# FFN down-projection: Winograd left-hand sums formed as activations appear, spilled to DRAM and streamed back, with a new weight-block loader

A Trainium2 kernel in Tile, reviewed for correctness before it was run.

## The reference

~~~python
import jax, jax.numpy as jnp
from jax import lax
import numpy as np
D_MODEL = 1024
BATCH = 1
SEQ = 1024
DEPTH = 1
POOL_WIDTH = 512
POOL_WINDOWS = (2, 4, 8, 16)
N_POOL_GROUPS = len(POOL_WINDOWS)
POOL_GROUP = POOL_WIDTH // N_POOL_GROUPS
N_Q_HEADS = 8
N_KV_HEADS = 2
HEAD_DIM = 64
Q_GROUP = N_Q_HEADS // N_KV_HEADS
Q_WIDTH = N_Q_HEADS * HEAD_DIM
KV_WIDTH = N_KV_HEADS * HEAD_DIM
WINDOW = 128
BLOCK = 128
N_BRANCHES = 2
IN_WIDTH = POOL_WIDTH + Q_WIDTH + 2 * KV_WIDTH + N_BRANCHES * D_MODEL
D_FF = ((8 * D_MODEL + 3 * 256 - 1) // (3 * 256)) * 256
EPS = 1e-6
kernel_name = "hybrid_pool_swa_gated_encoder"
def rms_norm(x, gain):
    xf = x.astype(jnp.float32)
    y = xf * lax.rsqrt(jnp.mean(xf * xf, axis=-1, keepdims=True) + EPS)
    return (y * gain.astype(jnp.float32)).astype(x.dtype)
def alibi_slopes():
    h = jnp.arange(1, N_Q_HEADS + 1, dtype=jnp.float32)
    return jnp.exp2(-8.0 * h / N_Q_HEADS)
def multiscale_pool(z, w_group, scale):
    B, S, _ = z.shape
    zf = z.astype(jnp.float32)
    cs = jnp.pad(jnp.cumsum(zf, axis=1), ((0, 0), (1, 0), (0, 0)))
    t = jnp.arange(S)
    outs = []
    for g, w in enumerate(POOL_WINDOWS):
        sl = slice(g * POOL_GROUP, (g + 1) * POOL_GROUP)
        lo = jnp.clip(t - w // 2, 0, S)
        hi = jnp.clip(t + w // 2, 0, S)
        csg = cs[..., sl]
        count = (hi - lo).astype(jnp.float32)[None, :, None]
        mean = (csg[:, hi] - csg[:, lo]) / count
        outs.append(mean - zf[..., sl])
    d = jnp.stack(outs, axis=2).astype(z.dtype)
    y = jnp.einsum("bsgc,gcd->bsgd", d, w_group).reshape(B, S, POOL_WIDTH)
    return y * scale
def band_blocks(t, nb):
    B = t.shape[0]
    t = jnp.pad(t, ((0, 0), (BLOCK, BLOCK), (0, 0), (0, 0)))
    t = t.reshape(B, nb + 2, BLOCK, N_KV_HEADS, HEAD_DIM)
    return jnp.concatenate([t[:, :-2], t[:, 1:-1], t[:, 2:]], axis=2)
def windowed_gqa(q, k, v, sink):
    B, S, _ = q.shape
    nb = S // BLOCK
    qb = (q * (HEAD_DIM ** -0.5)).reshape(B, nb, BLOCK, N_KV_HEADS, Q_GROUP, HEAD_DIM)
    kb = band_blocks(k.reshape(B, S, N_KV_HEADS, HEAD_DIM), nb)
    vb = band_blocks(v.reshape(B, S, N_KV_HEADS, HEAD_DIM), nb)
    scores = jnp.einsum("bnqhgd,bnkhd->bnhgqk", qb, kb).astype(jnp.float32)
    a = jnp.arange(BLOCK)[:, None]
    c = jnp.arange(3 * BLOCK)[None, :]
    absdist = jnp.abs(a - c + BLOCK)
    kpos = (jnp.arange(nb)[:, None] - 1) * BLOCK + jnp.arange(3 * BLOCK)[None, :]
    kvalid = (kpos >= 0) & (kpos < S)
    mask = (absdist <= WINDOW)[None, :, :] & kvalid[:, None, :]
    slopes = alibi_slopes().reshape(N_KV_HEADS, Q_GROUP)[:, :, None, None]
    scores = scores - slopes * absdist.astype(jnp.float32)
    scores = jnp.where(mask[None, :, None, None, :, :], scores, -jnp.inf)
    sink_l = sink.astype(jnp.float32).reshape(N_KV_HEADS, Q_GROUP)[:, :, None, None]
    m = jnp.maximum(jnp.max(scores, axis=-1, keepdims=True), sink_l)
    p = jnp.exp(scores - m)
    denom = jnp.sum(p, axis=-1, keepdims=True) + jnp.exp(sink_l - m)
    p = (p / denom).astype(v.dtype)
    out = jnp.einsum("bnhgqk,bnkhd->bnqhgd", p, vb)
    return out.reshape(B, S, Q_WIDTH)
def setup_inputs(seed: int = 0) -> dict:
    key = jax.random.key(seed)
    ks = jax.random.split(key, 16)
    f32 = jnp.float32
    def dense(k, shape, fan_in):
        return jax.random.normal(k, shape, f32) * (fan_in ** -0.5)
    def gain(k, shape):
        return 1.0 + 0.05 * jax.random.normal(k, shape, f32)
    return {
        "x": jax.random.normal(ks[0], (BATCH, SEQ, D_MODEL), f32),
        "norm_mix": gain(ks[1], (DEPTH, D_MODEL)),
        "w_in": dense(ks[2], (DEPTH, D_MODEL, IN_WIDTH), D_MODEL),
        "w_pool_group": dense(ks[3], (DEPTH, N_POOL_GROUPS, POOL_GROUP, POOL_GROUP), POOL_GROUP),
        "pool_scale": gain(ks[4], (DEPTH, POOL_WIDTH)),
        "sink": 0.5 * jax.random.normal(ks[5], (DEPTH, N_Q_HEADS), f32),
        "w_pool_branch": dense(ks[6], (DEPTH, POOL_WIDTH, D_MODEL), POOL_WIDTH),
        "w_attn_branch": dense(ks[7], (DEPTH, Q_WIDTH, D_MODEL), Q_WIDTH),
        "w_out": dense(ks[8], (DEPTH, D_MODEL, D_MODEL), D_MODEL),
        "norm_ffn": gain(ks[9], (DEPTH, D_MODEL)),
        "w_ffn_gate": dense(ks[10], (DEPTH, D_MODEL, D_FF), D_MODEL),
        "w_ffn_up": dense(ks[11], (DEPTH, D_MODEL, D_FF), D_MODEL),
        "w_ffn_down": dense(ks[12], (DEPTH, D_FF, D_MODEL), D_FF),
        "norm_final": gain(ks[13], (D_MODEL,)),
    }
def reference(x, norm_mix, w_in, w_pool_group, pool_scale, sink, w_pool_branch,
              w_attn_branch, w_out, norm_ffn, w_ffn_gate, w_ffn_up, w_ffn_down, norm_final):
    splits = [POOL_WIDTH,
              POOL_WIDTH + Q_WIDTH,
              POOL_WIDTH + Q_WIDTH + KV_WIDTH,
              POOL_WIDTH + Q_WIDTH + 2 * KV_WIDTH,
              POOL_WIDTH + Q_WIDTH + 2 * KV_WIDTH + D_MODEL]
    h = x
    for l in range(DEPTH):
        u = rms_norm(h, norm_mix[l])
        proj = u @ w_in[l]
        z_pool, q, k, v, g_pool, g_attn = jnp.split(proj, splits, axis=-1)
        y_pool = multiscale_pool(z_pool, w_pool_group[l], pool_scale[l]) @ w_pool_branch[l]
        y_attn = windowed_gqa(q, k, v, sink[l]) @ w_attn_branch[l]
        merged = jax.nn.sigmoid(g_pool) * y_pool + jax.nn.sigmoid(g_attn) * y_attn
        h = h + merged @ w_out[l]
        u = rms_norm(h, norm_ffn[l])
        h = h + (jax.nn.silu(u @ w_ffn_gate[l]) * (u @ w_ffn_up[l])) @ w_ffn_down[l]
    return rms_norm(h, norm_final)
_drawn_inputs = setup_inputs
def setup_inputs(seed=0):
    import zlib
    import numpy as np
    out = dict(_drawn_inputs(seed))
    spreads = {}
    factors = {'sink': 8.0}
    for name, (base, spread) in spreads.items():
        noise = np.random.default_rng([zlib.crc32(name.encode()), seed]).standard_normal(out[name].shape)
        drawn = base * np.exp(spread * noise) if base else spread * noise
        out[name] = __import__('jax').numpy.asarray(drawn.astype(out[name].dtype))
    for name, factor in factors.items():
        out[name] = (out[name] * factor).astype(out[name].dtype)
    return out
~~~

## The kernel before

This version passed the check below.

Parts that the change does not touch are left out, as marked.

~~~python
from contextlib import ExitStack, contextmanager
import concourse.bass as bass
import concourse.tile as tile
from concourse import mybir
from concourse.masks import make_identity
from concourse._compat import with_exitstack
F32 = mybir.dt.float32
F32R = mybir.dt.float32r
I32 = mybir.dt.int32
AF = mybir.ActivationFunctionType
ALU = mybir.AluOpType
P = 128
S = 1024
D = 1024
KT = D // P
NT = S // P
HALF = 512
POOL_WINDOWS = (2, 4, 8, 16)
NH = 8
HD = 64
FF = 2816
NF = FF // P
EPS = 1e-6
NEG = -3.0e38
C_Q = 512
C_K = 1024
C_V = 1152
C_G = 1280
PAD = 8
SPILL = 14
TAIL = 3
STEPS = (0, 0, 1, 1, 1, 1, 1, 1, 2, 0, 1, 1, 1, 1, 2, 2, 1, 2, 2)
LAG = 3
P_AT = 1
BIAS_AT = 5
U2_BUFS = 3
F_POOL = 1
LO_POOL = (0, 1)
P_POOL = ((0, 2), (1, 0))
WO_POOL = {'P1': 1, 'P2': 4, 'P5': 3, 'P7': 2, 'P6': 4, 'P3': 0, 'P4': 4}
AB_POOL = 0
Q_POOL = ((1, 0), (0, 1))
Q_AT = (5, 8)
P6_POOL = (0, 1, 0)
P3_TAIL = 1
P4_TAIL = 1
LAST = (0, 3)
POOL_HEADS = (1, 3)
@with_exitstack
def encoder_kernel(ctx, tc, x, norm_mix, w_in, w_pool_group, pool_scale, sink, w_pool_branch,
                   w_attn_branch, w_out, norm_ffn, w_ffn_gate, w_ffn_up, w_ffn_down, norm_final, out):
    nc = tc.nc
    x, out = x[0], out[0]
    w_in, w_out = w_in[0], w_out[0]
    w_pb, w_ab = w_pool_branch[0], w_attn_branch[0]
    w_g, w_u, w_d = w_ffn_gate[0], w_ffn_up[0], w_ffn_down[0]
    const = ctx.enter_context(tc.tile_pool(name="const", bufs=1))
    wpool = ctx.enter_context(tc.tile_pool(name="wpool", bufs=1))
    psum = ctx.enter_context(tc.tile_pool(name="psum", bufs=8, space=bass.MemoryType.PSUM))
    dram = ctx.enter_context(tc.tile_pool(name="dram", bufs=1, space=bass.MemoryType.DRAM))
    h_dram = dram.tile([S, D], F32, name="h_dram")
    g_dram = dram.tile([2 * D, S], F32, name="g_dram")
    act_dram = dram.tile([SPILL * P, S], F32, name="act_dram")
    q_dram = dram.tile([2 * P, S], F32, name="q_dram")
    a_dram = dram.tile([512, S], F32, name="a_dram")
    p_dram = dram.tile([512, S], F32, name="p_dram")
    def bank(name="b"):
        return psum.tile([P, 512], F32, tag="b", name=name)
    def as32(t):
        return t.bitcast(F32)
    def split(src, hi, lo, scale=None, eng=None):
        if scale is None:
            ins = nc.scalar.copy(out=hi, in_=src)
            (eng or nc.vector).tensor_tensor(out=lo, in0=src, in1=as32(hi), op=ALU.subtract)
        else:
            ins = nc.scalar.activation(out=hi, in_=src, func=AF.Copy, scale=scale)
            nc.vector.scalar_tensor_tensor(out=lo, in0=src, scalar=scale, in1=as32(hi),
                                           op0=ALU.mult, op1=ALU.subtract)
        return ins.ins
    specs, ready = [], []
    state = {"used": 0}
    def raw_tile():
        return wpool.tile([P, 1024], F32, tag="raw", bufs=4, name="raw")
    def load_cols(w, k0, c0, width=256):
        raw = raw_tile()[:, :4 * width].rearrange("p (k c) -> p k c", c=width)
        nc.sync.dma_start(out=raw, in_=w[k0 * P:(k0 + 4) * P, c0:c0 + width].rearrange("(k p) c -> p k c", p=P))
        return raw
    def split_chunk(src, eng=None):
        hi = wpool.tile([P, 512], F32R, tag="whi", bufs=4, name="whi")
        lo = wpool.tile([P, 512], F32R, tag="wlo", bufs=4, name="wlo")
        if len(src.shape) == 3:
            split(src, hi.rearrange("p (k c) -> p k c", c=P), lo.rearrange("p (k c) -> p k c", c=P), eng=eng)
        else:
            split(src, hi, lo, eng=eng)
        return hi, lo
    def ahead(n):
        for _ in range(n):
            if len(ready) < len(specs):
                ready.append(specs[len(ready)]())
    def weights():
        i = state["used"]
        if i == len(ready):
            ahead(1)
        state["used"] = i + 1
        got, ready[i] = ready[i], None
        return got
    ORDER = ("P1", "P2", "P5", "P6", "P7", "P3", "P4")
    A_OF = {"P1": "A11", "P2": "A12", "P3": "S4", "P4": "A22", "P5": "S1", "P6": "S2", "P7": "S3"}
    BANK = {"P1": "Z", "P2": "Z", "P5": "X", "P3": "X", "P7": "Y", "P4": "Y", "P6": "W"}
    blocks = {}
    def block_weights(w, c0, unit, prod, kind, eng):
        if (prod == "P2" and kind != "whole") or (prod == "P1" and kind == "early"):
            return split_chunk(load_cols(w, 0 if prod == "P1" else 4, c0, P), eng)
        if prod == ("P5" if kind == "early" else "P1"):
            both = [load_cols(w, 4 * i, c0) for i in range(2)]
            blocks[unit] = [[both[i][:, :, s * P:(s + 1) * P] for s in range(2)] for i in range(2)]
        (b11, b12), (b21, b22) = blocks[unit]
        def less(out, x0, x1):
            nc.gpsimd.tensor_tensor(out=out, in0=x0, in1=x1, op=ALU.subtract)
            return out
        if prod == "P1":
            return split_chunk(b11)
        if prod == "P2":
            return split_chunk(b21)
        if prod == "P5":
            return split_chunk(less(b11, b12, b11))
        if prod == "P6":
            return split_chunk(less(b11, b22, b11))
        if prod == "P7":
            return split_chunk(less(b12, b22, b12))
        if prod == "P3":
            return split_chunk(b22)
        return split_chunk(less(b21, b21, b11))
    def queue_products(sequence, columns, kinds, eng_of=lambda unit: None):
        for unit, prod in sequence:
            specs.append(lambda unit=unit, prod=prod: block_weights(
                *columns(unit), unit, prod, kinds.get(unit, "whole"), eng_of(unit)))
    psb, sb = {}, {}
    def product(unit, prod, combos, tile_of, dest, result, cols=slice(0, HALF), w=None):
        wh, wl = w or weights()
        key = (unit, BANK[prod])
        opening = prod not in ("P2", "P3", "P4")
        if opening and key not in psb:
            psb[key] = bank(BANK[prod])
        ps = psb[key][:, cols]
        hi, lo = combos[A_OF[prod]]
        for k in range(4):
            c = slice(k * P, (k + 1) * P)
            for i, (wt, at) in enumerate(((wh, hi), (wh, lo), (wl, hi))):
                nc.tensor.matmul(ps, wt[:, c], at[:, k, cols], start=opening and k == 0 and i == 0,
                                 stop=k == 3 and i == 2, skip_group_check=not opening)
        add = dict(op=ALU.add)
        if prod == "P1":
            if (unit, "s1") not in sb:
                sb[unit, "s1"] = tile_of("s1", unit)
            nc.scalar.copy(out=sb[unit, "s1"][:, cols], in_=ps)
        elif prod == "P2":
            if cols.stop == HALF:
                result(unit, 0, 0, psb[key])
        elif prod == "P5":
            sb[unit, "s5"] = tile_of("s5", unit)
            nc.scalar.copy(out=sb[unit, "s5"], in_=ps)
        elif prod == "P6":
            nc.vector.tensor_tensor(out=sb[unit, "s1"], in0=ps, in1=sb[unit, "s1"], **add)
        elif prod == "P7":
            t = tile_of("t3", unit)
            nc.vector.tensor_tensor(out=t, in0=ps, in1=sb[unit, "s1"], **add)
            out = dest(unit, 1, 1) or t
            nc.gpsimd.tensor_tensor(out=out, in0=t, in1=sb[unit, "s5"], **add)
            result(unit, 1, 1, out)
        elif prod == "P3":
            out = dest(unit, 0, 1) or sb[unit, "s5"]
            nc.vector.tensor_tensor(out=out, in0=ps, in1=sb[unit, "s1"], **add)
            result(unit, 0, 1, out)
        else:
            out = dest(unit, 1, 0) or sb[unit, "s1"]
            nc.vector.tensor_tensor(out=out, in0=ps, in1=sb[unit, "s1"], **add)
            result(unit, 1, 0, out)
    def mm3(ps, wh, wl, xh, xl, first, last):
# ... lines 180 to 182 left out
    warm = const.tile([P, 1], F32, name="warm")
    nc.vector.memset(warm, 0.0)
    nc.scalar.activation(out=warm, in_=warm, func=AF.Square)
    mhalf = const.tile([P, 1], F32, name="mhalf")
    nc.gpsimd.memset(mhalf, -0.5)
    gain = const.tile([P, D], F32, name="gain_mix", tag="gain", bufs=1)
    ident = const.tile([P, P], F32, name="ident")
    make_identity(nc, ident)
    sink_b = const.tile([P, NH], F32, name="sink_b")
    nsink = const.tile([P, NH], F32, name="nsink")
    psc = const.tile([P, 4], F32, name="psc")
    def rstd_of(ssq, pool):
        ms = pool.tile([P, 1], F32, tag="ms", bufs=2, name="ms")
        nc.vector.tensor_scalar(out=ms, in0=ssq, scalar1=1.0 / D, scalar2=EPS, op0=ALU.mult, op1=ALU.add)
        rstd = pool.tile([P, 1], F32, tag="rstd", bufs=2, name="rstd")
        nc.gpsimd.tensor_tensor(out=rstd, in0=ms, in1=mhalf, op=ALU.pow)
        return rstd
    def transposed(src, emit):
        for b in range(2):
# ... lines 202 to 205 left out
            emit(b, ps.rearrange("p (k c) -> p k c", c=P))
    def half_of(half):
        return slice(half * HALF, (half + 1) * HALF)
    UNITS = {("g", i): C_G + 2 * i * P for i in range(8)}
    UNITS.update({"z01": 0, "z23": 2 * P, "kv": C_K, "q01": C_Q, "q23": C_Q + 2 * P})
    early_units = [("g", i) for i in range(4)]
    deferred = ["q23", ("g", 6), ("g", 7)]
    kinds = {u: "early" for u in early_units}
    kinds.update({u: "deferred" for u in deferred})
    sequence = [(u, p) for i in range(2) for p in ORDER[:2] for u in early_units[2 * i:2 * i + 2]]
    sequence += [(u, p) for p in ORDER[2:] for u in early_units[:2]]
    sequence += [(u, p) for u in early_units[2:] for p in ORDER[2:]]
    for u in ("z01", "z23", ("g", 4), ("g", 5), "kv", "q01"):
        sequence += [(u, p) for p in ORDER]
    sequence += [(u, p) for u in deferred for p in ORDER if p != "P2"]
    sequence += [(u, "P2") for u in deferred[1:] + deferred[:1]]
    queue_products(sequence, lambda u: (w_in, UNITS[u]), kinds,
                   lambda u: nc.gpsimd if u in early_units[:2] else None)
    big = tc.alloc_tile_pool(name="big", bufs=2, side="right")
    u_rest = tc.alloc_tile_pool(name="u_rest", bufs=1, side="right")
    combos = {}
    a1 = [big.tile([P, 8, HALF], F32R, tag="big", name="a1") for _ in range(2)]
    for i, name in enumerate(("A11", "A12")):
        combos[name] = tuple(t[:, 4 * i:4 * i + 4] for t in a1)
    for name in ("S1", "S2", "S3", "S4", "A22"):
        combos[name] = tuple(u_rest.tile([P, 4, HALF], F32R, name="%s_%s" % (name, p)) for p in ("hi", "lo"))
    st = tc.alloc_tile_pool(name="st", bufs=1, side="right")
    later, smp_pool, sigmoids = [], [], []
    def in_tile(tag, unit):
        if tag == "c11" and smp_pool:
            return smp_pool[0].tile([P, HALF], F32, tag="ptl", bufs=3, name="c11")
        pool = const if tag == "c11" else st if tag == "s1" else later[0]
        return pool.tile([P, HALF], F32, tag=tag, bufs={"s1": 4, "c11": 1}.get(tag, 2), name=tag)
    zt, qq, kkh, kkl = {}, {}, {}, {}
    vv = {}
    def in_dest(unit, row, col):
        if unit in ("z01", "z23"):
            g = 2 * (unit == "z23") + col
            return zt[g][:, PAD + row * HALF:PAD + (row + 1) * HALF]
        return None
    def in_result(unit, row, col, src):
        sl = half_of(row)
        if unit[0] == "g":
# ... lines 249 to 267 left out
    def use_k(sl, src):
        scale = HD ** -0.5
        for g in range(2):
# ... lines 271 to 274 left out
            for o in (own, other):
                nc.vector.scalar_tensor_tensor(out=kkl[g][o, sl], in0=src[own], scalar=scale,
                                               in1=as32(kkh[g][own, sl]), op0=ALU.mult, op1=ALU.subtract)
    def use_v(row, src):
        ps = bank("vtp")
        for i in range(4):
# ... lines 281 to 294 left out
    xin = tc.alloc_tile_pool(name="xin", bufs=1)
    xts, gains = [], []
    def load_x(t):
        xt = xin.tile([P, D], F32, tag="xt", bufs=3, name="xt")
        for cs in ((half_of(0), half_of(1)) if t == 0 else (slice(0, D),)):
            nc.sync.dma_start(out=xt[:, cs], in_=x[t * P:(t + 1) * P, cs])
        if t == 0:
            row = xin.tile([1, D], F32, name="gain_row")
            nc.sync.dma_start(out=row, in_=norm_mix[0:1, :])
            ones = xin.tile([1, P], F32, name="ones")
# ... lines 305 to 310 left out
    def block_columns(t, u):
# ... lines 312 to 324 left out
        f1, f2 = u_first[t - 4][:, half_of(0)], u_first[t - 4][:, half_of(1)]
        def combine(out, in0, in1, op, eng=nc.gpsimd):
            eng.tensor_tensor(out=out, in0=in0, in1=in1, op=op)
            return out
        s = xin.tile([P, HALF], F32, tag="s", bufs=2, name="s")
# ... lines 330 to 338 left out
    for t in range(NT):
        xt = xts[t]
        junk = xin.tile([P, D], F32, tag="junk", bufs=1, name="junk")
        ssq = xin.tile([P, 1], F32, tag="ssq", bufs=2, name="ssq")
        if t == 0:
            sq2 = xin.tile([P, 2], F32, name="sq2")
# ... lines 345 to 351 left out
        ut = xin.tile([P, D], F32, tag="ut", bufs=6, name="ut")
# ... lines 353 to 377 left out
    later.append(tc.alloc_tile_pool(name="st2", bufs=1, side="right"))
    both = const.tile([P, D], F32, tag="gain", bufs=1, name="dist")
# ... lines 380 to 386 left out
    zp = tc.alloc_tile_pool(name="zp", bufs=1)
# ... lines 388 to 390 left out
    wg_raw = zp.tile([P, 4, P], F32, name="wg_raw")
    nc.sync.dma_start(out=wg_raw, in_=w_pool_group[0].rearrange("g c d -> c g d"))
    wg_hi = zp.tile([P, 4, P], F32R, name="wg_hi")
    wg_lo = zp.tile([P, 4, P], F32R, name="wg_lo")
    split(wg_raw, wg_hi, wg_lo)
    edge_n = zp.tile([P, 4, 2, PAD], F32, name="edge_n")
    edge_i = zp.tile([P, 4, 2, PAD], I32, name="edge_i")
# ... lines 398 to 405 left out
    def z_tile(g):
        zt[g] = z = zp.tile([P, S + 2 * PAD], F32, tag="z", bufs=3, name="z")
        nc.gpsimd.memset(z[:, :PAD], 0.0)
        nc.gpsimd.memset(z[:, PAD + S:], 0.0)
    def windows(g):
        win, z = POOL_WINDOWS[g], zt[g]
        cur, span, length = z, 1, S + 2 * PAD
        while span < win:
            length -= span
            nxt = zp.tile([P, S + 2 * PAD], F32, tag="zs", bufs=2, name="zs")
# ... lines 416 to 421 left out
        edge = zp.tile([P, 2, PAD], F32, tag="edge", bufs=2, name="edge")
# ... lines 423 to 433 left out
        d_hi = zp.tile([P, S], F32R, tag="d_hi", bufs=1, name="d_hi")
        d_lo = zp.tile([P, S], F32R, tag="d_lo", bufs=1, name="d_lo")
        yield
        split(d, d_hi, d_lo)
        for half in range(2):
# ... lines 439 to 442 left out
            p = zp.tile([P, HALF], F32, tag="p", bufs=2, name="p")
# ... lines 444 to 448 left out
    for i, (unit, prod) in enumerate(sequence[:-len(deferred)]):
# ... lines 450 to 456 left out
        if prod == "P1" and unit == "kv":
# ... lines 458 to 461 left out
            att = tc.alloc_tile_pool(name="att", bufs=1)
            vv[0] = att.tile([P, NT, 2, 2, HD], F32R, name="vv")
            for g in range(2):
                kkh[g] = att.tile([P, S], F32R, tag="kkh", bufs=2, name="kkh")
                kkl[g] = att.tile([P, S], F32R, tag="kkl", bufs=2, name="kkl")
            for h in range(4):
                qq[h] = att.tile([P, S], F32R, tag="qq", bufs=4, name="qq")
# ... lines 469 to 475 left out
    u_rest.release()
    def queue_maps(w, eng=nc.gpsimd):
        for j in range(0, KT, 2):
            box = {}
# ... lines 480 to 487 left out
    pp = tc.alloc_tile_pool(name="pp", bufs=1, side="right")
    p_hi, p_lo = [pp.tile([P, 4, S], F32R, name=n) for n in ("p_hi", "p_lo")]
    merged = []
    def halves(pool, names):
        return [pool.tile([P, 4, S], F32R, name=n) for n in names]
# ... lines 493 to 499 left out
    def load_gate(pool, j, half):
        gt = pool.tile([P, HALF], F32, tag="sg", bufs=4, name="sg")
# ... lines 502 to 509 left out
    smp = tc.alloc_tile_pool(name="smp", bufs=1)
    smp_pool.append(smp)
    att2 = tc.alloc_tile_pool(name="att2", bufs=1)
# ... lines 513 to 519 left out
    def load_q(h):
        raw = raw_tile()
        nc.sync.dma_start(out=raw, in_=q_dram[h * P:(h + 1) * P, :])
        for i in range(2):
            qq[4 + 2 * h + i] = (att2 if h == 0 else att).tile([P, S], F32R, tag="qq", bufs=2 if h == 0 else 4,
# ... lines 525 to 527 left out
    sm = tc.alloc_tile_pool(name="sm", bufs=1)
    def bias_of(g):
        bias = sm.tile([P, 4, 3 * P], F32, tag="bias", bufs=2, name="bias")
# ... lines 531 to 534 left out
    def scores(g, n, bias):
# ... lines 536 to 539 left out
        s = sm.tile([P, 4, 3 * P], F32, tag="s", bufs=3, name="s")
        mx = sm.tile([P, 4], F32, tag="mx", bufs=3, name="mx")
# ... lines 542 to 549 left out
        negm = sm.tile([P, 4], F32, tag="negm", bufs=3, name="negm")
# ... lines 551 to 553 left out
        se = sm.tile([P, 4], F32, tag="se", bufs=3, name="se")
        nc.vector.tensor_tensor(out=se, in0=negm, in1=sink_b[:, hs], op=ALU.add)
        den = sm.tile([P, 4], F32, tag="den", bufs=3, name="den")
# ... lines 557 to 568 left out
    def probs(unit):
        g, n, j0, nj, s = unit
        pt = []
        for jj in range(nj):
# ... lines 573 to 576 left out
            hi = smp.tile([P, 512], F32R, tag="pth", bufs=3, name="pth")
            lo = smp.tile([P, 512], F32R, tag="ptl", bufs=3, name="ptl")
# ... lines 579 to 581 left out
    def values(unit, pt):
# ... lines 583 to 588 left out
        low = const.tile([P, HALF], F32, tag="c11", bufs=1, name="low")[:HD]
        nc.scalar.copy(out=low, in_=ps[HD:])
        at = smp.tile([P, 2, P], F32, tag="at", bufs=2, name="at")
# ... lines 592 to 601 left out
    def branch_step():
        b, j, half = pool_steps.pop(0)
        sl = half_of(half)
        if b == 0:
# ... lines 606 to 608 left out
            if not merged:
                merged.extend(big.tile([P, KT, HALF], F32, tag="big", name="merged") for _ in range(2))
        else:
            if not brs:
                pp.release()
                brs.append(tc.alloc_tile_pool(name="br", bufs=1, side="right"))
# ... lines 615 to 661 left out
    def operands_of(w, rows, nk, a_block, pool, w_eng=None, beside=None):
# ... lines 663 to 673 left out
        def operands(prod, k):
# ... lines 675 to 678 left out
            elif prod == "P5":
                a = pool[0].tile([P, HALF], F32, tag="sum", bufs=2, name="sum")
# ... lines 681 to 690 left out
            elif prod == "P6":
                a, b = a21, a11
                nc.vector.tensor_tensor(out=a, in0=a22, in1=a, op=sub)
                nc.gpsimd.tensor_tensor(out=b, in0=b, in1=block(0, 0, k, prod), op=ALU.add)
            elif prod == "P4":
                a, b = a22, block(1, 0, k, prod)
                nc.gpsimd.tensor_tensor(out=b, in0=b, in1=a11, op=sub)
            else:
                a, b = a12, block(1, 1, k, prod)
                nc.vector.tensor_tensor(out=a, in0=a12, in1=a21, op=sub)
            if not pool:
                return split_chunk(b) + split_chunk(a)
            ah = pool[0].tile([P, HALF], F32R, tag="ah", bufs=4, name="ah")
            al = pool[0].tile([P, HALF], F32R, tag="al", bufs=4, name="al")
            ins = split(a, ah, al)
            if beside is not None:
                beside(prod, k, ins)
            return split_chunk(b, w_eng and w_eng(prod, k)) + (ah, al)
        return load, operands
    def block_products(order, shared, nk, tails, done, after=lambda prod, t: None, groups=None):
        groups = {} if groups is None else groups
        for prod in order:
            opening = prod not in shared
            ps = groups[prod] = [bank("dn%d" % t) for t in range(4)] if opening else groups[shared[prod]]
            def accumulate(k, t, got):
                wh, wl, ah, al = got
                ts = slice(t * P, (t + 1) * P)
                for e, (at, wt) in enumerate(((ah, wh), (ah, wl), (al, wh))):
                    nc.tensor.matmul(ps[t], at[:, ts], wt, start=opening and k == 0 and e == 0,
                                     stop=k == nk - 1 and e == 2, skip_group_check=not opening)
            late = tails.get(prod, 1)
            for k in range(nk - late):
                got = weights()
# ... lines 724 to 733 left out
            ahead(late)
            if prod not in tails:
                for t in range(4):
                    done(prod, t, ps[t])
    first = tc.alloc_tile_pool(name="first", bufs=1)
    combos = {}
    for name in ("A11", "A12"):
        combos[name] = tuple(first.tile([P, 4, HALF], F32R, name="%s_%s" % (name, s)) for s in ("hi", "lo"))
    op = tc.alloc_tile_pool(name="op", bufs=1)
    gain2 = const.tile([P, D], F32, tag="gain", bufs=1, name="gain_ffn")
    nc.scalar.dma_start(out=gain2, in_=norm_ffn[0:1, :].partition_broadcast(P))
    WO_ORDER = ("P1", "P2", "P5", "P7", "P6", "P3", "P4")
    NO = KT // 2
    _, wo_operands = operands_of(w_out, (range(NO), range(NO, KT)), NO,
                                 lambda i, r, k: merged[r][:, NO * i + k], [op],
                                 lambda prod, k: nc.vector if WO_POOL[prod] <= k else nc.gpsimd)
    def queue_wo(products):
        for prod in products:
            for k in range(NO):
                specs.append(lambda prod=prod, k=k: wo_operands(prod, k))
    queue_wo(WO_ORDER[:2])
    queue_maps(w_ab, nc.gpsimd if AB_POOL else nc.vector)
    queue_wo(WO_ORDER[2:])
    while len(pool_steps) > KT:
        branch_step()
    o = []
    p1, p2 = [[op.tile([P, HALF], F32, name="p%d_%d" % (i, t)) for t in range(4)] for i in (1, 2)]
    pend = []
    def add_to(t, c, src, eng=None):
        (eng or nc.vector).tensor_tensor(out=o[t][:, half_of(c)], in0=src, in1=o[t][:, half_of(c)], op=ALU.add)
    def square(t, c, pool):
        junk = pool.tile([P, HALF], F32, tag="junk", bufs=1, name="junk")
        nc.scalar.activation(out=junk, in_=o[t][:, half_of(c)], func=AF.Square, scale=D ** -0.5,
                             accum_out=ssq[:, c, t:t + 1])
    def rstd_row(t, pool):
        ms = pool.tile([P, 1], F32, tag="ms", bufs=4, name="ms")
        nc.vector.scalar_tensor_tensor(out=ms, in0=ssq[:, 0, t:t + 1], scalar=EPS, in1=ssq[:, 1, t:t + 1],
                                       op0=ALU.add, op1=ALU.add)
        rstd = pool.tile([P, 1], F32, tag="rstd", bufs=4, name="rstd")
        nc.gpsimd.tensor_tensor(out=rstd, in0=ms, in1=mhalf, op=ALU.pow)
        return rstd
    def second_norm(t):
        nc.sync.dma_start(out=h_dram[t * P:(t + 1) * P, :], in_=o[t])
        rstd = rstd_row(t, ot)
        u2 = ot.tile([P, D], F32, tag="u2", bufs=U2_BUFS, name="u2")
        nc.vector.scalar_tensor_tensor(out=u2, in0=o[t], scalar=rstd, in1=gain2, op0=ALU.mult, op1=ALU.mult)
        pend.append((u2, t))
    def finish():
        u2, t = pend.pop(0)
        ts = slice((t % 4) * P, (t % 4 + 1) * P)
        def emit(b, pv):
            m = merged[t // 4][:, 4 * b:4 * b + 4, ts]
            nc.scalar.copy(out=m, in_=pv)
            if t < 4:
                hi, lo = combos["A1%d" % (b + 1)]
                if LO_POOL[b]:
                    split(m, hi[:, :, ts], lo[:, :, ts], eng=nc.gpsimd)
                else:
                    split(pv, hi[:, :, ts], lo[:, :, ts])
        transposed(u2, emit)
    def wo_done(prod, t, ps):
        if prod == "P1":
            nc.scalar.copy(out=p1[t], in_=ps)
        elif prod == "P2":
            nc.scalar.copy(out=p2[t], in_=ps)
        elif prod == "P5":
            add_to(4 + t, 1, ps)
            add_to(t, 1, ps)
        elif prod == "P7":
            add_to(4 + t, 1, ps)
        elif prod == "P6":
            nc.vector.tensor_tensor(out=p1[t], in0=ps, in1=p1[t], op=ALU.add)
            for (r, c), pool in zip(((t, 1), (4 + t, 0), (4 + t, 1)), P6_POOL):
                add_to(r, c, p1[t], nc.gpsimd if pool else nc.vector)
            square(4 + t, 1, ot)
        elif prod == "P3":
            add_to(t, 1, ps)
            square(t, 1, ot)
# ... lines 812 to 814 left out
    def wo_after(prod, t):
        if prod == "P4":
            finish()
            if t + U2_BUFS < NT // 2:
                second_norm(t + U2_BUFS)
        elif t < U2_BUFS:
            second_norm(t)
    EARLY = 2
    FU = [(m_, j) for j in range(NF // 2) for m_ in range(2)]
    f_kinds = {("f",) + u: "early" for u in FU[:2 * EARLY]}
    f_seq = [(m_, j, p) for j in range(EARLY) for p in ORDER[:2] for m_ in range(2)]
    f_seq += [(m_, 0, p) for p in ORDER[2:] for m_ in range(2)]
    f_seq += [(m_, j, p) for j in range(1, NF // 2) for m_ in range(2) for p in ORDER[2 if j < EARLY else 0:]]
    f_seq = [(("f", m_, j), p) for m_, j, p in f_seq]
    queue_products(f_seq, lambda u: ((w_g, w_u)[u[1]], 2 * u[2] * P), f_kinds,
                   lambda u: nc.gpsimd if u in f_kinds and F_POOL else None)
    wo_groups = {}
    def wo_products(products):
        block_products(products, {"P2": "P1", "P4": "P7"}, NO, {"P3": P3_TAIL, "P4": P4_TAIL}, wo_done, wo_after, wo_groups)
    wo_products(WO_ORDER[:2])
    while pool_steps:
        branch_step()
    brs[0].release()
    early = tc.alloc_tile_pool(name="early", bufs=1, side="right")
    ot = tc.alloc_tile_pool(name="ot", bufs=1)
    for t in range(NT):
        o.append(ot.tile([P, D], F32, tag="o", bufs=NT, name="o"))
        nc.sync.dma_start(out=o[t], in_=x[t * P:(t + 1) * P, :])
    ssq = ot.tile([P, 2, NT], F32, name="ssq2")
    for t in range(NT // 2):
# ... lines 845 to 849 left out
    def u_block(name):
        for k in range(4):
            hi, lo = (t[:, k] for t in combos[name])
            a11, a12, a21, a22 = (merged[r][:, 4 * i + k] for r in range(2) for i in range(2))
            s = a22
            if name == "S1":
                nc.vector.tensor_tensor(out=s, in0=a21, in1=s, op=ALU.add)
            elif name == "S2":
                nc.gpsimd.tensor_tensor(out=s, in0=s, in1=a11, op=ALU.subtract)
            elif name == "S3":
                s = a21
                nc.vector.tensor_tensor(out=s, in0=a11, in1=s, op=ALU.subtract)
            elif name == "S4":
                nc.gpsimd.tensor_tensor(out=s, in0=a12, in1=s, op=ALU.subtract)
            split(s, hi, lo)
    DN_ORDER = ("P1", "P5", "P2", "P7", "P6", "P4", "P3")
    NK = NF // 2
    ROWS = (list(range(SPILL, NF)) + list(range(NK + 1, SPILL)) + [NK], list(range(NK)))
    acts, dn_pool, down = {}, [], []
    def load_h(prod, k, ins):
        if prod == "P5" and 2 <= k < 2 + NT:
            with tc.issue_after(ins):
                nc.scalar.dma_start(out=o[k - 2], in_=h_dram[(k - 2) * P:(k - 1) * P, :])
    load_down, down_operands = operands_of(w_d, ROWS, NK, lambda i, r, k: acts[ROWS[i][k]][:, half_of(r)], dn_pool,
                                           beside=load_h)
    for prod in DN_ORDER:
        for k in range(NK):
            down.append(lambda prod=prod, k=k: down_operands(prod, k))
    kept = {}
    sig = {}
    early_tiles = {tag: early.tile([P, HALF], F32, name=tag) for tag in ("s1g", "s1u")}
    late_pools = []
    def ff_tile(tag, unit):
        if tag == "c11":
            return in_tile(tag, unit)
        tag += "gu"[unit[1]]
        if not late_pools:
            return early_tiles[tag]
        return late_pools[1].tile([P, HALF], F32, tag=tag, bufs=1 if tag[-1] == "u" else 2, name=tag)
    def open_late():
        ot.release()
        op.release()
        second = tc.alloc_tile_pool(name="second", bufs=1)
        for name in ("S1", "S2", "S3", "S4", "A22"):
            combos[name] = tuple(second.tile([P, 4, HALF], F32R, name="%s_%s" % (name, s)) for s in ("hi", "lo"))
        late_pools.extend((second, tc.alloc_tile_pool(name="ff", bufs=1)))
    def ff_result(unit, row, col, src):
        m_, j = unit[1:]
        f = 2 * j + col
        if m_ == 0:
            out = ff_tile("c11", unit) if (row, col) == (0, 0) else src
            nc.scalar.activation(out=out, in_=src, func=AF.Silu)
            sig[j, row, col] = out
            return
        g = sig.pop((j, row, col))
        if f >= SPILL:
            i = (f - SPILL) // 4
            if i not in kept:
                kept[i] = big.tile([P, 4, S], F32, tag="big", name="act")
            nc.vector.tensor_tensor(out=kept[i][:, (f - SPILL) % 4, half_of(row)], in0=src, in1=g, op=ALU.mult)
        else:
            nc.vector.tensor_tensor(out=g, in0=src, in1=g, op=ALU.mult)
            nc.gpsimd.dma_start(out=act_dram[f * P:(f + 1) * P, half_of(row)], in_=g)
    made = set(("A11", "A12"))
    for i, (unit, prod) in enumerate(f_seq):
        if i < NT // 2:
            finish()
            if i + U2_BUFS < NT // 2:
                second_norm(NT // 2 + i + U2_BUFS)
        name = A_OF[prod]
        if unit[2] == 1 and not late_pools:
            open_late()
            u_block("A22")
            u_block("S1")
            made |= set(("A22", "S1"))
        if name not in made:
            u_block(name)
            made.add(name)
        product(unit, prod, combos, ff_tile, lambda *_: None, ff_result)
        ahead(1)
        if len(ready) == len(specs) and not acts:
            acts.update({SPILL + f: kept[f // 4][:, f % 4] for f in range(NF - SPILL)})
            for k in range(0, 8, 2):
                load_down(0, 0, k, "P1")
        if (unit, prod) == f_seq[-1]:
            specs.append(down[0])
    late_pools[1].release()
    late_pools[0].release()
    first.release()
    early.release()
    spilled = tc.alloc_tile_pool(name="spilled", bufs=1, side="right")
    for f in [12, 10] + list(range(0, 10, 2)):
        t = spilled.tile([P, 2, S], F32, name="act%d" % f)
        nc.sync.dma_start(out=t, in_=act_dram[f * P:(f + 2) * P, :].rearrange("(f p) q -> p f q", p=P))
        acts[f], acts[f + 1] = t[:, 0], t[:, 1]
        if f == 10:
            load_down(0, 0, 8, "P1")
            load_down(0, 0, 10, "P1")
    gain3 = const.tile([P, D], F32, tag="gain", bufs=1, name="gain_fin")
    nc.scalar.dma_start(out=gain3, in_=norm_final.rearrange("(o d) -> o d", o=1).partition_broadcast(P))
    dn = tc.alloc_tile_pool(name="dn", bufs=1)
    dn_pool.append(dn)
    specs += down[1:]
    ahead(2)
    o = [dn.tile([P, D], F32, tag="o", bufs=NT, name="o") for _ in range(NT)]
    ssq = dn.tile([P, 2, NT], F32, name="ssq3")
    def last_norm(t):
        rstd = rstd_row(t, dn)
        nc.scalar.activation(out=o[t][:, :HALF], in_=o[t][:, :HALF], func=AF.Copy, scale=rstd)
        nc.sync.dma_start(out=out[t * P:(t + 1) * P, :HALF], in_=o[t][:, :HALF])
        cs = half_of(1)
        nc.vector.scalar_tensor_tensor(out=o[t][:, cs], in0=o[t][:, cs], scalar=rstd, in1=gain3[:, cs],
                                       op0=ALU.mult, op1=ALU.mult)
        nc.sync.dma_start(out=out[t * P:(t + 1) * P, cs], in_=o[t][:, cs])
    def use_gain(t):
        nc.gpsimd.tensor_tensor(out=o[t][:, :HALF], in0=o[t][:, :HALF], in1=gain3[:, :HALF], op=ALU.mult)
    s1 = [dn.tile([P, HALF], F32, name="p1_%d" % t) for t in range(4)]
    def done(prod, t, ps):
        if prod == "P1":
            nc.scalar.copy(out=s1[t], in_=ps)
        elif prod == "P5":
            add_to(4 + t, 1, ps)
            add_to(t, 1, ps)
        elif prod == "P2":
            add_to(t, 0, ps)
            square(t, 0, dn)
            use_gain(t)
        elif prod == "P7":
            add_to(4 + t, 1, ps)
        elif prod == "P6":
            nc.vector.tensor_tensor(out=s1[t], in0=ps, in1=s1[t], op=ALU.add)
            add_to(t, 1, s1[t], nc.gpsimd)
            add_to(4 + t, 0, s1[t])
            add_to(4 + t, 1, s1[t])
            square(4 + t, 1, dn)
        elif prod == "P4":
            add_to(4 + t, 0, ps)
            square(4 + t, 0, dn)
            use_gain(4 + t)
            last_norm(4 + t)
        else:
            add_to(t, 1, ps)
            square(t, 1, dn)
            last_norm(t)
    block_products(DN_ORDER, {"P2": "P1", "P4": "P7"}, NK, {"P3": TAIL}, done)
    dn.release()
    spilled.release()
    big.release()
_INS = ["x", "norm_mix", "w_in", "w_pool_group", "pool_scale", "sink", "w_pool_branch", "w_attn_branch", "w_out",
        "norm_ffn", "w_ffn_gate", "w_ffn_up", "w_ffn_down", "norm_final"]
_OUTS = [((1, S, D), "float32")]
def kernel(**inputs):
    import numpy as _np
    import concourse.bacc as _bacc
    import concourse.tile as _tile
    from concourse import mybir as _mybir
    from concourse.bass_utils import run_bass_kernel_spmd as _run
    nc = _bacc.Bacc("TRN2", target_bir_lowering=False, num_devices=1)
    arrays, args = {}, []
    for name in _INS:
        a = _np.ascontiguousarray(inputs[name])
        arrays[f"in_{name}_dram"] = a
        args.append(nc.dram_tensor(f"in_{name}_dram", a.shape, _mybir.dt.from_np(a.dtype), kind="ExternalInput").ap())
    for i, (shape, dtype) in enumerate(_OUTS):
        dt = _mybir.dt.from_np(_np.dtype(dtype))
        args.append(nc.dram_tensor(f"out_{i}_dram", shape, dt, kind="ExternalOutput").ap())
    with _tile.TileContext(nc, schedule_with_timeline_sim=True) as tc:
        encoder_kernel(tc, *args)
    r = _run(nc, [arrays], core_ids=[0])
    got = tuple(r.results[0][f"out_{i}_dram"] for i in range(len(_OUTS)))
    return got[0]
~~~

## The change

The down product used to keep or reload all activations and rebuild its Winograd operands block by block. The new version splits the FF dimension by tile parity, so each `j` of the gate/up loop yields A11, A12, A21 and A22 together. `sums_of` forms S1 to S4 at once and spills them to `act_dram`, and the down phase streams one ready-made operand per product. The weight sums are chained in resident `t%d` tiles, and eight A11 blocks stay in SBUF.

~~~diff
--- before.py
+++ after.py
@@ -26,9 +26,9 @@
 C_K = 1024
 C_V = 1152
 C_G = 1280
 PAD = 8
-SPILL = 14
+KEPT = 8
 TAIL = 3
 STEPS = (0, 0, 1, 1, 1, 1, 1, 1, 2, 0, 1, 1, 1, 1, 2, 2, 1, 2, 2)
 LAG = 3
 P_AT = 1
@@ -59,9 +59,9 @@
     psum = ctx.enter_context(tc.tile_pool(name="psum", bufs=8, space=bass.MemoryType.PSUM))
     dram = ctx.enter_context(tc.tile_pool(name="dram", bufs=1, space=bass.MemoryType.DRAM))
     h_dram = dram.tile([S, D], F32, name="h_dram")
     g_dram = dram.tile([2 * D, S], F32, name="g_dram")
-    act_dram = dram.tile([SPILL * P, S], F32, name="act_dram")
+    act_dram = dram.tile([7 * NF // 2 * P, HALF], F32, name="act_dram")
     q_dram = dram.tile([2 * P, S], F32, name="q_dram")
     a_dram = dram.tile([512, S], F32, name="a_dram")
     p_dram = dram.tile([512, S], F32, name="p_dram")
     def bank(name="b"):
@@ -863,16 +863,60 @@
                 nc.gpsimd.tensor_tensor(out=s, in0=a12, in1=s, op=ALU.subtract)
             split(s, hi, lo)
     DN_ORDER = ("P1", "P5", "P2", "P7", "P6", "P4", "P3")
     NK = NF // 2
-    ROWS = (list(range(SPILL, NF)) + list(range(NK + 1, SPILL)) + [NK], list(range(NK)))
     acts, dn_pool, down = {}, [], []
+    w_dn = w_d.rearrange("(j i p) c -> i p j c", i=2, p=P)
     def load_h(prod, k, ins):
         if prod == "P5" and 2 <= k < 2 + NT:
             with tc.issue_after(ins):
                 nc.scalar.dma_start(out=o[k - 2], in_=h_dram[(k - 2) * P:(k - 1) * P, :])
-    load_down, down_operands = operands_of(w_d, ROWS, NK, lambda i, r, k: acts[ROWS[i][k]][:, half_of(r)], dn_pool,
-                                           beside=load_h)
+    dn_raws, t_sums = {}, {}
+    SUM_ROW = {name: i * NK for i, name in enumerate(("A11", "S1", "A12", "S3", "S2", "A22", "S4"))}
+    KEPT_OF = {"A11": KEPT}
+    def load_down(i, c, k, prod):
+        n = min(2, NK - k)
+        dn_raws[i, c, prod, k] = raw_tile().rearrange("p (f c) -> p f c", f=2)
+        nc.sync.dma_start(out=dn_raws[i, c, prod, k][:, :n], in_=w_dn[i][:, k:k + n, half_of(c)])
+    def dn_block(i, c, k, prod):
+        if k % 2 == 0 and (i, c, prod, k) not in dn_raws:
+            load_down(i, c, k, prod)
+        return dn_raws[i, c, prod, k - k % 2][:, k % 2]
+    def act_block(name, k):
+        if k < KEPT_OF.get(name, 0):
+            return kept[0][:, k // 2, half_of(k % 2)]
+        if (name, k) not in acts:
+            n = min(2, NK - k)
+            pair = dn_pool[0].tile([P, 2, HALF], F32, tag="ab", bufs=4, name="ab")
+            at = (SUM_ROW[name] + k) * P
+            nc.sync.dma_start(out=pair[:, :n], in_=act_dram[at:at + n * P, :].rearrange("(f p) q -> p f q", p=P))
+            for f in range(n):
+                acts[name, k + f] = pair[:, f]
+        return acts.pop((name, k))
+    def down_operands(prod, k):
+        sub = dict(op=ALU.subtract)
+        if prod in ("P1", "P2", "P3"):
+            b = dn_block(prod != "P1", prod == "P3", k, prod)
+        elif prod == "P5":
+            b, b11 = dn_block(0, 1, k, prod), dn_block(0, 0, k, prod)
+            nc.gpsimd.tensor_tensor(out=b, in0=b, in1=b11, **sub)
+        elif prod == "P7":
+            b22, b12 = dn_block(1, 1, k, prod), dn_block(0, 1, k, prod)
+            t_sums[k] = b = dn_pool[0].tile([P, HALF], F32, name="t%d" % k)
+            nc.gpsimd.tensor_tensor(out=b, in0=b22, in1=b12, **sub)
+        elif prod == "P6":
+            b = t_sums[k]
+            nc.gpsimd.tensor_tensor(out=b, in0=b, in1=dn_block(0, 0, k, prod), op=ALU.add)
+        else:
+            b = dn_block(1, 0, k, prod)
+            nc.gpsimd.tensor_tensor(out=b, in0=b, in1=t_sums[k], **sub)
+        a = act_block(A_OF[prod], k)
+        if not dn_pool:
+            return split_chunk(b) + split_chunk(a)
+        ah = dn_pool[0].tile([P, HALF], F32R, tag="ah", bufs=4, name="ah")
+        al = dn_pool[0].tile([P, HALF], F32R, tag="al", bufs=4, name="al")
+        load_h(prod, k, split(a, ah, al))
+        return split_chunk(b) + (ah, al)
     for prod in DN_ORDER:
         for k in range(NK):
             down.append(lambda prod=prod, k=k: down_operands(prod, k))
     kept = {}
@@ -901,16 +945,35 @@
             nc.scalar.activation(out=out, in_=src, func=AF.Silu)
             sig[j, row, col] = out
             return
         g = sig.pop((j, row, col))
-        if f >= SPILL:
-            i = (f - SPILL) // 4
-            if i not in kept:
-                kept[i] = big.tile([P, 4, S], F32, tag="big", name="act")
-            nc.vector.tensor_tensor(out=kept[i][:, (f - SPILL) % 4, half_of(row)], in0=src, in1=g, op=ALU.mult)
+        name = ("A11", "A12", "A21", "A22")[2 * row + col]
+        if name == "A11" and j < KEPT:
+            if 0 not in kept:
+                kept[0] = big.tile([P, 4, S], F32, tag="big", name="act")
+                kept[1] = big.tile([P, 4, S], F32, tag="big", name="sums")
+            out = kept[0][:, j // 2, half_of(j % 2)]
         else:
-            nc.vector.tensor_tensor(out=g, in0=src, in1=g, op=ALU.mult)
-            nc.gpsimd.dma_start(out=act_dram[f * P:(f + 1) * P, half_of(row)], in_=g)
+            out = g
+        nc.vector.tensor_tensor(out=out, in0=src, in1=g, op=ALU.mult)
+        block_of[name] = out
+        if name != "A21" and out is g:
+            spill(name, j, g)
+        if len(block_of) == 4:
+            sums_of(j)
+            block_of.clear()
+    block_of = {}
+    def spill(name, j, src):
+        at = (SUM_ROW[name] + j) * P
+        nc.gpsimd.dma_start(out=act_dram[at:at + P, :], in_=src)
+    def sums_of(j):
+        a11, a12, a21, a22 = (block_of[n] for n in ("A11", "A12", "A21", "A22"))
+        s1, s2, s3, s4 = (kept[1][:, 2 * (j % 2) + i // 2, half_of(i % 2)] for i in range(4))
+        sub = ALU.subtract
+        for name, eng, out, in0, in1, op in (("S1", nc.vector, s1, a21, a22, ALU.add), ("S3", nc.vector, s3, a11, a21, sub),
+                                             ("S2", nc.gpsimd, s2, s1, a11, sub), ("S4", nc.gpsimd, s4, a12, s2, sub)):
+            eng.tensor_tensor(out=out, in0=in0, in1=in1, op=op)
+            spill(name, j, out)
     made = set(("A11", "A12"))
     for i, (unit, prod) in enumerate(f_seq):
         if i < NT // 2:
             finish()
@@ -926,30 +989,23 @@
             u_block(name)
             made.add(name)
         product(unit, prod, combos, ff_tile, lambda *_: None, ff_result)
         ahead(1)
-        if len(ready) == len(specs) and not acts:
-            acts.update({SPILL + f: kept[f // 4][:, f % 4] for f in range(NF - SPILL)})
+        if len(ready) == len(specs) and not dn_raws:
             for k in range(0, 8, 2):
                 load_down(0, 0, k, "P1")
         if (unit, prod) == f_seq[-1]:
             specs.append(down[0])
     late_pools[1].release()
     late_pools[0].release()
     first.release()
     early.release()
-    spilled = tc.alloc_tile_pool(name="spilled", bufs=1, side="right")
-    for f in [12, 10] + list(range(0, 10, 2)):
-        t = spilled.tile([P, 2, S], F32, name="act%d" % f)
-        nc.sync.dma_start(out=t, in_=act_dram[f * P:(f + 2) * P, :].rearrange("(f p) q -> p f q", p=P))
-        acts[f], acts[f + 1] = t[:, 0], t[:, 1]
-        if f == 10:
-            load_down(0, 0, 8, "P1")
-            load_down(0, 0, 10, "P1")
     gain3 = const.tile([P, D], F32, tag="gain", bufs=1, name="gain_fin")
     nc.scalar.dma_start(out=gain3, in_=norm_final.rearrange("(o d) -> o d", o=1).partition_broadcast(P))
     dn = tc.alloc_tile_pool(name="dn", bufs=1)
     dn_pool.append(dn)
+    load_down(0, 0, 8, "P1")
+    load_down(0, 0, 10, "P1")
     specs += down[1:]
     ahead(2)
     o = [dn.tile([P, D], F32, tag="o", bufs=NT, name="o") for _ in range(NT)]
     ssq = dn.tile([P, 2, NT], F32, name="ssq3")
@@ -992,9 +1048,8 @@
             square(t, 1, dn)
             last_norm(t)
     block_products(DN_ORDER, {"P2": "P1", "P4": "P7"}, NK, {"P3": TAIL}, done)
     dn.release()
-    spilled.release()
     big.release()
 _INS = ["x", "norm_mix", "w_in", "w_pool_group", "pool_scale", "sink", "w_pool_branch", "w_attn_branch", "w_out",
         "norm_ffn", "w_ffn_gate", "w_ffn_up", "w_ffn_down", "norm_final"]
 _OUTS = [((1, S, D), "float32")]
~~~

## The check

The check is the build for the chip, then a run in the instruction-level simulator with its race detector on. The run must end, and the outputs must be finite and agree with the reference within bounds. The ways it can end:

A. it passes
B. a data race: two accesses to the same memory (SBUF, PSUM or DRAM) that nothing orders, a PSUM bank conflict among them
C. a semaphore race: a wait that different increments can meet, or an increment or clear that is not ordered with a wait and can change what the wait sees
D. deadlock or hang: instructions wait on each other for ever, whether the build finds the cycle, the simulator stops, or the run times out
E. NaN or inf turns up in an output or on the way
F. wrong values: finite, but they differ from the reference by more than the check allows
G. a read of memory that was never written or still holds another tile's data, or an access out of bounds
H. the build refuses the kernel: no space, an operand or instruction that the hardware rules do not allow, or a check of the builder such as low-precision accumulation
I. the chip stops the program with an error

## The review, before the run

**Grouping of the four blocks (least trusted).** `ff_result` collects blocks in one dict keyed only by block name: `block_of[name] = out`. It fires on `if len(block_of) == 4: sums_of(j)`. This requires all four up-projection results of one `j` to arrive before any result of the next.

`f_seq` does not deliver them that way. With `EARLY = 2`, its first eight entries are P1 and P2 of `j=0`, then P1 and P2 of `j=1`. The remaining products of `j=0` come only after those. Results for `m_ == 1`:

- i=3, `j=0` P2: `block_of = {A11(0)}`.
- i=7, `j=1` P2: A11 is overwritten and becomes A11(1).
- i=13, 15, 17, `j=0` P7, P3, P4: A22(0), A12(0), A21(0) arrive. Length is 4 and `sums_of(0)` runs with A11(1). S3, S2 and S4 of row 0 are wrong. The dict is cleared.
- `j=1` P7, P3, P4: three entries only. `sums_of(1)` is never called.
- `j=2` P2: A11(2) is the fourth entry. `sums_of(2)` runs with A22, A12 and A21 of `j=1`.
- The shift continues to `j=10`. The last three blocks are left in the dict unused.

`sums_of` therefore runs ten times, for j = 0, 2, …, 10. In `act_dram`, block row 1 of S1, S2, S3 and S4 has no writer.

The reader takes all eleven rows. For P5, `act_block("S1", 0)` loads `n = 2` blocks from row `SUM_ROW["S1"] = 11`, so block 12 arrives unwritten. The simulator holds NaN there. `split(a, ah, al)` at k=1 passes it to the P5 matmuls, and `add_to(4 + t, 1, ps)` and `add_to(t, 1, ps)` spread it into the residual. P7, P6 and P3 repeat this. Most other S rows would be finite but mixed between neighbouring `j`.

**Algebra, closed.** P7 holds B22−B12, P6 adds B11, and P4 takes B21 minus that. P5 is B12−B11. These match `done`. `w_dn` splits rows by parity, matching `f = 2 * j + col`.

**Indices, closed.** `7 * NF // 2 * P` is 77·128 rows, and the last block ends at (66+10+1)·128. The k=10 pair uses `n = 1`. Boolean `i`, `c` hash like 0 and 1, so preloaded P1 keys match; a bool index on an access pattern is a small build risk.

**`big` slots, closed.** `kept[0]` is first written at i=3, while both `merged` tiles still hold the two slots. That write waits for the S4 `u_block`. Meanwhile the single `c11` slot and banks Z(1,0), Z(0,1) and Z(1,1) are held. The `u_block` work uses only `merged` and `second`, needing none of those, so no cycle forms.

**`sums` slots, closed.** Each `j` uses four half rows, alternating by `j % 2`. Tile orders rewrites after the spill DMA.

**`t3g`, `s5g`, `s1g`, closed for slots.** Even with the one-`j` delay, two buffers suffice: the tiles of `j=1` are last read at `j=2` P2, before `j=3` needs the slot.

**DRAM ordering, closed.** Spills on the GpSimd queue and reloads on the Sync queue touch one tracked tile, so written rows are ordered.

**`raw` and `ab` rings, closed.** Both are consumed in spec order; P5 and P7 need two raw tiles per pair out of four.

**Space, closed.** Dropping `spilled` frees 56 KiB per partition. `ab` and `t%d` add 16 and 22 KiB.

**Engine rules, closed.** The GpSimd sums read SBUF only. The up product has one PSUM input at most. Down-phase PSUM groups are unchanged.

The missing S rows come back as NaN before the finite mixing errors can be compared. An explicit uninitialised-read report is the nearest alternative.

A 2%, B 2%, C 1%, D 4%, E 64%, F 8%, G 16%, H 2%, I 1%.

Forecast: E

## The result

The version produced NaN or inf.

~~~text
NonfiniteError: act_dram_68 has 65536 nan elements, 50%
~~~

## The repair

A later version passed the same check. Against the failing version:

~~~diff
--- before.py
+++ after.py
@@ -949,30 +949,29 @@
         name = ("A11", "A12", "A21", "A22")[2 * row + col]
         if name == "A11" and j < KEPT:
             if 0 not in kept:
                 kept[0] = big.tile([P, 4, S], F32, tag="big", name="act")
                 kept[1] = big.tile([P, 4, S], F32, tag="big", name="sums")
             out = kept[0][:, j // 2, half_of(j % 2)]
         else:
             out = g
         nc.vector.tensor_tensor(out=out, in0=src, in1=g, op=ALU.mult)
-        block_of[name] = out
+        block_of[j, name] = out
         if name != "A21" and out is g:
             spill(name, j, g)
-        if len(block_of) == 4:
+        if all((j, n) in block_of for n in ("A11", "A12", "A21", "A22")):
             sums_of(j)
-            block_of.clear()
     block_of = {}
     def spill(name, j, src):
         at = (SUM_ROW[name] + j) * P
         nc.gpsimd.dma_start(out=act_dram[at:at + P, :], in_=src)
     def sums_of(j):
-        a11, a12, a21, a22 = (block_of[n] for n in ("A11", "A12", "A21", "A22"))
+        a11, a12, a21, a22 = (block_of.pop((j, n)) for n in ("A11", "A12", "A21", "A22"))
         s1, s2, s3, s4 = (kept[1][:, 2 * (j % 2) + i // 2, half_of(i % 2)] for i in range(4))
         sub = ALU.subtract
         for name, eng, out, in0, in1, op in (("S1", nc.vector, s1, a21, a22, ALU.add), ("S3", nc.vector, s3, a11, a21, sub),
                                              ("S2", nc.gpsimd, s2, s1, a11, sub), ("S4", nc.gpsimd, s4, a12, s2, sub)):
             eng.tensor_tensor(out=out, in0=in0, in1=in1, op=op)
             spill(name, j, out)
     made = set(("A11", "A12"))
     for i, (unit, prod) in enumerate(f_seq):
         if i < NT // 2:
~~~

## Why

`ff_result` files each finished activation block under its name alone, `block_of[name] = out`. It then takes four names to mean four blocks of one `j`: `if len(block_of) == 4:` calls `sums_of(j)` and `block_of.clear()`. This holds only if every `j` completes before the next one delivers a block.

`f_seq` breaks that assumption. `EARLY = 2` puts P1 and P2 of `j=0` and of `j=1` first. The other `j=0` products follow, then the other `j=1` products. For the up projection (`m_ == 1`) the events are:

- i=3: P2 of `j=0` stores A11(0).
- i=7: P2 of `j=1` overwrites it with A11(1). The dict still has one entry.
- i=13, 15, 17: P7, P3 and P4 of `j=0` add A22, A12 and A21. The length is 4, `sums_of(0)` runs and the dict is cleared.
- P7, P3 and P4 of `j=1` add three entries. Its A11 has already been spent, so `sums_of(1)` is not called.
- P2 of `j=2` supplies the fourth entry and `sums_of(2)` runs on three blocks of `j=1`. The shift lasts to `j=10`.

So `sums_of` runs for 0 and 2 to 10, and `spill` never writes row 1 of S1, S2, S3 or S4.

The numbers in the message fit this. A block of `act_dram` is 128 × 512 = 65,536 elements. `act_block` loads pairs, `n = min(2, NK - k)`, so a full pair is 131,072 elements. One unwritten block of a pair is 65,536 NaN, which is 50%. The figure cannot refer to the whole buffer, whose 77 blocks would make one block about 1.3%.

The first such pair in `DN_ORDER` is S1 at k=0 for P5, rows 11 and 12 with row 12 unwritten. The A11 rows that P1 reads (8 to 10) and all A12 and A22 rows are spilled at once in `ff_result` and do not depend on the dict. The message does not say which S pair it met. S3, S2 and S4 at k=0 would give the same count, so S1 follows from code order only.

The same fault also mixes finite rows. S3, S2 and S4 of row 0 use A11(1). For `j` from 2 to 10, A12, A21 and A22 come from the previous `j`. The run stopped before any comparison with the reference, so no run shows this.

All the changed lines of the repair serve this fault:

- `block_of[j, name] = out` keeps A11(0) beside A11(1).
- `all((j, n) in block_of ...)` fires only when the four blocks of that same `j` are present.
- `block_of.pop((j, n))` removes exactly those four.
- Dropping `block_of.clear()` is needed too. With the new keys it would discard A11(1) when `j=0` completes, and `j=1` could then never complete.

Now `sums_of` runs once for each of the eleven `j`, so every S row that is read is written, and from its own blocks. This cures the fault and does not merely silence the check: the mixing goes with the gap, and the repaired version passed. The spill layout, `act_block`, the weight sums and the pool changes stay as they were.

## On a chip

Yes: by the code, block row 1 of each S operand would be loaded from DRAM that this kernel never wrote, and most other S rows would hold sums mixed from two `j` values. The output would be wrong whatever the unwritten bytes held. This rests on the code; nothing shown says what those bytes hold on a chip.

## The review in hindsight

The review named the cause and the letter. The deciding step was to unroll `f_seq` with `EARLY = 2` and follow the dict entry by entry: "i=7, `j=1` P2: A11 is overwritten and becomes A11(1)", then "`sums_of(1)` is never called". From there it matched writers to readers and found that the first P5 pair takes in block 12 unwritten. That is one bad block of two, just what the 50% in the message says.

It did not say where the NaN would first be reported. It followed the value through `split`, the P5 matmuls and the residual, while the message already names `act_dram`. The letter does not depend on that.

Its closed items on `big`, the rings, space and weight algebra agree with the repaired version, which left those lines alone and passed.

## What to carry to other kernels

When a change collects partial results and fires on a count, list the order in which the producer loop really delivers them, prologue included, and check that entries of two trips cannot meet under one key. Key the collection by trip as well as by name, test that one trip's entries are all present, and remove only that trip's entries. Then count the calls of the consumer against the rows the reader will load: here ten calls stood against eleven rows. In a NaN message, compare the element count and the percentage with block and transfer sizes, since they can tell how much of one read was never written.
